# A change to a kernel

A Trainium2 kernel in raw Bass. Each change is traced through the code before it is run; then its result is given, and at the end why.

## The inputs

From the reference program:

~~~python
D_MODEL = 1024
BATCH = 1
SEQ = 1024
DEPTH = 1
N_MEM = 256
HEAD_DIM = 64
MIX_WIDTH = D_MODEL
NSA_HEADS = (MIX_WIDTH // 2) // HEAD_DIM
NSA_KV_GROUPS = 2
NSA_HPG = NSA_HEADS // NSA_KV_GROUPS
NSA_WIDTH = NSA_HEADS * HEAD_DIM
NSA_KV_WIDTH = NSA_KV_GROUPS * HEAD_DIM
CMP_BLOCK = 32
CMP_STRIDE = 16
CMP_HIDDEN = 2 * HEAD_DIM
SEL_BLOCK = 64
SEL_TOPK = 8
WINDOW = 512
Q_BLOCK = 128
RET_HEADS = (MIX_WIDTH - NSA_WIDTH) // HEAD_DIM
RET_WIDTH = RET_HEADS * HEAD_DIM
RET_CHUNK = 128
ROPE_BASE = 10000.0
PROJ_WIDTH = NSA_WIDTH + 6 * NSA_KV_WIDTH + 3 * NSA_HEADS + 4 * RET_WIDTH
PROJ_SPLIT_POINTS = (NSA_WIDTH, NSA_WIDTH + 6 * NSA_KV_WIDTH,
                     NSA_WIDTH + 6 * NSA_KV_WIDTH + 3 * NSA_HEADS)
MEM_HEADS = 4
MEM_WIDTH = MEM_HEADS * HEAD_DIM
N_GROUPS = 4
EXPERTS_PER_GROUP = 8
N_EXPERTS = N_GROUPS * EXPERTS_PER_GROUP
TOP_K_IN_GROUP = 2
EXPERT_FF = D_MODEL // 4
MOE_BLOCK = 128
EPS = 1e-6
NEG_INF = -1e30
FORCE_SCORE = 1e9
~~~

The reference program's inputs, by name, type and shape:

~~~text
x: float32 [1, 1024, 1024]
mem: float32 [1, 256, 1024]
mix_norm: float32 [1, 1024]
w_in: float32 [1, 1024, 3352]
nsa_q_norm: float32 [1, 64]
nsa_kcmp_norm: float32 [1, 64]
nsa_ksel_norm: float32 [1, 64]
nsa_kwin_norm: float32 [1, 64]
cmp_pos_k: float32 [1, 32, 64]
cmp_pos_v: float32 [1, 32, 64]
cmp_k_w1: float32 [1, 2048, 128]
cmp_k_w2: float32 [1, 128, 64]
cmp_v_w1: float32 [1, 2048, 128]
cmp_v_w2: float32 [1, 128, 64]
nsa_out_norm: float32 [1, 512]
ret_out_norm: float32 [1, 512]
w_out: float32 [1, 1024, 1024]
mem_x_norm: float32 [1, 1024]
mem_kv_norm: float32 [1, 1024]
mem_wq: float32 [1, 1024, 256]
mem_wkv: float32 [1, 1024, 512]
mem_q_norm: float32 [1, 64]
mem_k_norm: float32 [1, 64]
mem_wo: float32 [1, 256, 1024]
ffn_norm: float32 [1, 1024]
router_group_w: float32 [1, 1024, 4]
router_group_b: float32 [1, 4]
router_expert_w: float32 [1, 4, 1024, 8]
router_expert_b: float32 [1, 4, 8]
exp_w_gate: float32 [1, 32, 1024, 256]
exp_w_up: float32 [1, 32, 1024, 256]
exp_w_down: float32 [1, 32, 256, 1024]
~~~

## The kernel

This version passes the check below. Parts that the changes do not touch are left out, as marked.

~~~python
from contextlib import ExitStack
import numpy as np
import concourse.bass as bass
from concourse import mybir
F32 = mybir.dt.float32
F32R = mybir.dt.float32r
BF16 = mybir.dt.bfloat16
I32 = mybir.dt.int32
ALU = mybir.AluOpType
ACT = mybir.ActivationFunctionType
AX = mybir.AxisListType
P = 128
D = 1024
S = 1024
KT = D // P
NT = S // P
HD = 64
NH = 8
# ... lines 19 to 21 left out
NMEM = 256
MH = 4
NC = 64
NCR = 63
CB = 32
CS = 16
NSEL = 16
NE = 32
# ... lines 30 to 35 stand in the diff
EPS = 1e-6
CHUNKS = [(1304, 512), (1816, 512), (2328, 512), (0, 512), (512, 512), (1024, 280), (2840, 512)]
RQ, RK, RV, Q, KV1, KV2, RG = range(7)
def pack(items):
    at, places = 0, {}
# ... lines 41 to 48 left out
                    ("place", 1), ("tile", 16), ("item", 48), ("thr4", 4)])
class Chain:
    def __init__(self, eng, sem, base=0):
        self.eng, self.sem, self.base, self.n = eng, sem, base, 0
    def __call__(self, ins):
        ins.then_inc(self.sem, 1)
        self.n += 1
        self.eng.wait_ge(self.sem, self.base + self.n)
# ... lines 57 to 59 left out
def phase_semaphores(nc, m):
    def take(name):
        m.taken.append(nc.alloc_semaphore(name=name))
        return m.taken[-1]
    return take
def bc(ap, shape):
    return ap.to_broadcast(shape)
def heads(ap, n=NH):
    return ap.rearrange("p (h d) -> p h d", h=n)
def phase_project(nc, m, io):
    with ExitStack() as st:
        sem = phase_semaphores(nc, m)
        sb = lambda n, s, d=F32: st.enter_context(nc.sbuf_tensor(n, s, d))
        ps = lambda n: st.enter_context(nc.psum_tensor(n, [P, 512], F32))
# ... lines 74 to 98 left out
        yp, sp_ = ps("yp"), ps("stp")
# ... lines 100 to 106 left out
        w, at = {}, 0
# ... lines 108 to 115 left out
        with nc.Block() as block:
            @block.sync
            def _(sp):
# ... lines 119 to 163 left out
            def _(act):
# ... lines 165 to 196 left out
                def body(i, last):
# ... lines 198 to 232 left out
            def _(pool):
# ... lines 234 to 242 left out
                def split(i):
                    pool.wait_ge(s["evac"], 5 * i + 5)
                    for b, t in enumerate((m.ksT, m.kwT)):
                        nc.gpsimd.tensor_copy(t[:, :, bass.ts(i, P)], kt[:, b]).then_inc(s["split"], 1)
                        pool.wait_ge(s["split"], 4 * i + 2 * b + 1)
                        nc.gpsimd.tensor_tensor(t[HD:P, :, bass.ts(i, P)], kt[HD:P, b], t[HD:P, :, bass.ts(i, P)],
                                                ALU.subtract).then_inc(s["split"], 1)
                        pool.wait_ge(s["split"], 4 * i + 2 * b + 2)
                def body(i, last):
# ... lines 252 to 259 left out
                    nc.gpsimd.tensor_tensor(pw[:], stat[:], m.mhalf[:, 0:12], ALU.pow).then_inc(s["rs"], 1)
# ... lines 261 to 275 left out
            def _(dve):
# ... lines 277 to 290 left out
                def body(i, last):
# ... lines 292 to 314 left out
                    nc.vector.tensor_scalar(stat[:], stat[:], 1.0 / HD, EPS, ALU.mult, ALU.add).then_inc(s["ms"], 1)
# ... lines 316 to 360 left out
            def _(pe):
# ... lines 362 to 389 left out
                def body(i):
# ... lines 391 to 438 left out
def phase_keys(nc, m, io):
    T = 2
    with ExitStack() as st:
        sem = phase_semaphores(nc, m)
        sb = lambda n, s, d=F32: st.enter_context(nc.sbuf_tensor(n, s, d))
        ps = lambda n: st.enter_context(nc.psum_tensor(n, [P, 512], F32))
# ... lines 445 to 452 left out
        spare = m.arena[:, 2 * m.slot_size:]
        wkv = spare[:, 0:KT * 512].rearrange("p (k n) -> p k n", k=KT)
        mem = spare[:, KT * 512:KT * 512 + T * D].rearrange("p (t d) -> p t d", t=T)
        hT = sb("memT", [P, KT, NMEM])
# ... lines 457 to 469 left out
        with nc.Block() as block:
            @block.sync
            def _(sp):
                sp.dma_start(mem, io["mem"].rearrange("(t p) d -> p t d", p=P)).then_inc(s["mem_in"], 16)
                sp.dma_start(gmem[:], io["g_memkv"]).then_inc(s["mem_in"], 16)
                sp.dma_start(wkv, io["mem_wkv"].rearrange("(k p) n -> p k n", p=P)).then_inc(s["wkv_in"], 16)
                sp.dma_start(m.middle[:], io["middle"]).then_inc(s["late_in"], 16)
                sp.dma_start(m.gout[:], io["g_out"][:, 0:512]).then_inc(s["late_in"], 16)
                for e in range(2):
                    load_expert(sp, m, io, e, e)
            @block.scalar
            def _(act):
# ... lines 482 to 519 left out
            def _(pool):
                pool.wait_ge(s["mms"], 1)
                nc.gpsimd.tensor_tensor(mpw[:, 0:T], mstat[:, T:2 * T], m.mhalf[:, 0:T], ALU.pow).then_inc(s["mrs"], 1)
                for t in range(T):
                    pool.wait_ge(s["kraw"], t + 1)
                    nc.gpsimd.tensor_copy(m.vm[:, t], kv[:, t, 256:512])
                pool.wait_ge(s["mms"], 2)
                nc.gpsimd.tensor_tensor(mpw[:], mstat[:], m.mhalf[:, 0:4 * T], ALU.pow).then_inc(s["mrs"], 1)
                pool.wait_ge(s["ms"], 1)
                nc.gpsimd.tensor_tensor(pw[0:NCR], stat[0:NCR], m.mhalf[0:NCR, 0:2], ALU.pow).then_inc(s["rs"], 1)
            @block.vector
            def _(dve):
# ... lines 532 to 586 left out
                nc.vector.tensor_scalar(stat[0:NCR], stat[0:NCR], 1.0 / HD, EPS, ALU.mult, ALU.add).then_inc(s["ms"], 1)
# ... lines 588 to 595 left out
            def _(pe):
# ... lines 597 to 647 left out
def phase_select(nc, m, io):
    with ExitStack() as st:
        sem = phase_semaphores(nc, m)
        sb = lambda n, s, d=F32: st.enter_context(nc.sbuf_tensor(n, s, d))
        ps = lambda n: st.enter_context(nc.psum_tensor(n, [P, 512], F32))
# ... lines 653 to 669 left out
        with nc.Block() as block:
            @block.sync
            def _(sp):
                for i in range(NT):
                    sp.dma_start(qT[:, i, :], m.q_d[i]).then_inc(qs[i], 16)
                sp.dma_start(m.w_out, io["w_out"].rearrange("(k p) n -> p k n", p=P)).then_inc(m.w_out_in, 16)
                sp.dma_start(m.wq, io["mem_wq"].rearrange("(k p) n -> p k n", p=P)).then_inc(m.w_out_in, 16)
                sp.dma_start(m.wo, io["mem_wo"].rearrange("(k p) n -> p k n", p=P)).then_inc(m.w_out_in, 16)
                for i in range(NT):
                    sp.wait_ge(s["taken"], i + 1)
                    if i:
                        sp.wait_ge(s["kept"], 16 * i)
                    sp.dma_start(m.oc_d[i * P:(i + 1) * P, 0:512], ocmp[i % 2][:]).then_inc(s["kept"], 16)
                sp.wait_ge(s["kept"], 16 * NT)
            @block.tensor
            def _(pe):
# ... lines 686 to 737 left out
            def _(act):
# ... lines 739 to 770 left out
            def _(dve):
# ... lines 772 to 801 left out
                nc.vector.memset(m.notselT[:], 0.0).then_inc(s["cleared"], 1)
# ... lines 803 to 815 left out
def phase_attend(nc, m, io):
    units = list(attention_units())
    before = list(m.taken)
    with ExitStack() as st:
        sem = phase_semaphores(nc, m)
        sb = lambda n, s, d=F32: st.enter_context(nc.sbuf_tensor(n, s, d))
# ... lines 822 to 824 left out
        probs = [sb(f"ap{b}", [P, S]) for b in range(2)]
        pT = [sb(f"apT{b}", [P, NT, P]) for b in range(2)]
        nmax = sb("anm", [P, 4])
# ... lines 828 to 830 left out
        stat, pw = sb("astat", [P, 8]), sb("apw", [P, 8])
        sc = [st.enter_context(nc.psum_tensor(f"asc{b}", [P, S], F32)) for b in range(2)]
# ... lines 833 to 839 stand in the diff
        first_piece = [0]
        for p in pieces:
# ... lines 842 to 845 left out
        with nc.Block() as block:
            @block.sync
            def _(sp):
                def store(i):
                    sp.wait_ge(s["out"], i + 1)
                    sp.dma_start(ocv[i, :, 0:512], out[:]).then_inc(s["oout"], 16)
                for i in range(NT):
                    if i:
                        sp.wait_ge(s["qsplit"], 2 * i)
                    for parity in range(2):
                        for half in range(2):
                            sp.dma_start(qT[HD * half:HD * half + HD, :, parity, :],
                                         m.q_d[i, HD * parity:HD * parity + HD, :].rearrange("p (a q) -> p a q", a=4)
                                         ).then_inc(s["q_in"], 16)
# ... lines 860 to 874 stand in the diff
                    i, h, branch, k0, n = units[u]
                    if u % PER == 0:
                        pe.wait_ge(s["qsplit"], 2 * (i + 1))
                    if u >= 2:
                        pe.wait_ge(s["expd"], u - 1)
# ... lines 880 to 899 left out
                    last.then_inc(s["scored"], 1)
                def turn(u):
                    pe.wait_ge(s["expd"], u + 1)
                    for j, (k, n) in enumerate(pieces[u]):
                        f = first_piece[u] + j
                        if f >= 2:
                            pe.wait_ge((s["evac0"], s["evac1"])[f % 2], f // 2)
# ... lines 907 to 909 left out
                        last.then_inc(s["turned"], 1)
                def values(u):
# ... lines 912 to 915 left out
                    pe.wait_ge(s["evac0"], (f + 1) // 2)
                    pe.wait_ge(s["evac1"], f // 2)
# ... lines 918 to 941 left out
            def _(act):
                def softmax(u):
                    i, h, branch, _, n = units[u]
                    act.wait_ge(s["nmax"], u + 1)
                    if u >= 2:
                        act.wait_ge(s["turned"], first_piece[u - 1])
                    if h == 0 and i >= 2:
                        act.wait_ge(s["rs"], i - 1)
                    nc.scalar.activation(probs[u % 2][:, 0:n * P], sc[u % 2][:, 0:n * P], ACT.Exp,
                                         bias=nmax[:, u % 4:u % 4 + 1],
                                         accum_out=den[i % 2][:, branch * NH + h:branch * NH + h + 1]
                                                 ).then_inc(s["expd"], 1)
                act.wait_ge(s["q_in"], 64)
                nc.scalar.activation(qhi[0][:], qT[:].rearrange("p a b q -> p (a b) q"), ACT.Copy).then_inc(s["qsplit"], 1)
                for u in range(U + 2):
                    if u < U:
                        softmax(u)
                    if u >= 2:
                        evacuate(act, lambda o, a: nc.scalar.activation(o, a, ACT.Copy), u - 2, 0, s["evac0"])
            @block.gpsimd
            def _(pool):
                def split(i):
                    pool.wait_ge(s["q_in"], 64 * (i + 1))
                    if i >= 2:
                        pool.wait_ge(s["scored"], PER * (i - 1))
                    q = qT[:].rearrange("p a b q -> p (a b) q")
                    nc.gpsimd.tensor_copy(qhi[i % 2][:], q).then_inc(s["qsplit"], 1)
                    pool.wait_ge(s["qsplit"], 2 * i + 1)
                    nc.gpsimd.tensor_tensor(qlo[i % 2][:], q, qhi[i % 2][:], ALU.subtract).then_inc(s["qsplit"], 1)
                split(1)
                for i in range(NT):
                    if i + 2 < NT:
                        split(i + 2)
                    pool.wait_ge(s["ms"], i + 1)
                    nc.gpsimd.tensor_tensor(pw[:], stat[:], m.mhalf[:, 0:8], ALU.pow).then_inc(s["rs"], 1)
            @block.vector
            def _(dve):
# ... lines 979 to 984 left out
                def gates(i):
# ... lines 986 to 992 left out
                    nc.vector.tensor_tensor(heads(t1[:]), heads(ov[0][:]), bc(w[b][:, 0:8].unsqueeze(2), [P, NH, HD]),
                                            ALU.mult).then_inc(s["read"], 1)
                    nc.vector.tensor_tensor(heads(t2[:]), heads(ov[1][:]), bc(w[b][:, 8:16].unsqueeze(2), [P, NH, HD]),
                                            ALU.mult).then_inc(s["read"], 1)
                STEPS = 6
                def finish(i, step):
                    b = i % 2
                    g3 = m.gate[:, i * 24:(i + 1) * 24].rearrange("p (h c) -> p c h", c=3)
                    if step == 1:
                        dve.wait_ge(s["read"], 2 * i + 2)
# ... lines 1003 to 1011 left out
                    elif step == 4:
                        done(nc.vector.tensor_reduce(stat[:], heads(t2[:]), AX.X, ALU.add))
                        nc.vector.tensor_scalar(stat[:], stat[:], 1.0 / HD, EPS, ALU.mult,
                                                ALU.add).then_inc(s["ms"], 1)
                    elif step == 5:
                        dve.wait_ge(s["rs"], i + 1)
                        done(nc.vector.tensor_tensor(heads(t1[:]), heads(t1[:]), bc(pw[:].unsqueeze(2), [P, NH, HD]),
                                                     ALU.mult))
                    else:
                        if i:
                            dve.wait_ge(s["oout"], 16 * i)
                        nc.vector.tensor_tensor(out[:], t1[:], m.gout[:], ALU.mult).then_inc(s["out"], 1)
                        dve.wait_ge(s["out"], i + 1)
                dve.wait_ge(s["qsplit"], 1)
                nc.vector.tensor_tensor(qlo[0][:], qT[:].rearrange("p a b q -> p (a b) q"), qhi[0][:],
                                        ALU.subtract).then_inc(s["qsplit"], 1)
                for u in range(U + 3 + STEPS):
                    if u < U:
                        maximum(u)
                    if 2 <= u < U + 2:
                        evacuate(dve, lambda o, a: nc.vector.tensor_copy(o, a), u - 2, 1, s["evac1"])
                    i, since = divmod(u - 2, PER)
                    if i >= 1 and since == 0:
                        gates(i - 1)
                    elif i >= 1 and since <= STEPS:
                        finish(i - 1, since)
# ... lines 1038 to 1044 stand in the diff
        for X, t in step:
            use[X, t] = f
            f += TURNS[X]
    with ExitStack() as st:
        sem = phase_semaphores(nc, m)
        sb = lambda n, s, d=F32: st.enter_context(nc.sbuf_tensor(n, s, d))
        ps = lambda n, w=512: st.enter_context(nc.psum_tensor(n, [P, w], F32))
# ... lines 1052 to 1058 left out
        qraw, qn, q2, om = [sb("x" + n, [P, 256]) for n in "qraw qn q2 om".split()]
        turned_to = {X: sb("xT" + X, [P, n, P]) for X, n in dict(A=8, B=8, C=2, D=8, E=2, F=8).items()}
        nm, den, rden, stq, pwq = [sb("x" + n, [P, 4]) for n in "nm den rden stq pwq".split()]
        ssA, msA, rsA, ssE, msE, rsE = [sb("x" + n, [P, 1]) for n in "ssA msA rsA ssE msE rsE".split()]
        sc = ps("xsc", 1024)
        tp = [ps("xtp0"), ps("xtp1")]
        pj = [ps("xpj0"), ps("xpj1")]
# ... lines 1066 to 1072 stand in the diff
        hv = m.h_d.rearrange("(t p) d -> t p d", p=P)
        with nc.Block() as block:
            @block.sync
            def _(sp):
                def load(t):
                    if t >= 2:
                        sp.wait_ge(s["turned"], use["A", t - 2] + 2)
                    sp.dma_start(o[t % 2][:], ocv[t]).then_inc(o_in[t % 2], 16)
                    sp.dma_start(m.x1[:, t, :], xv[t]).then_inc(o_in[t % 2], 16)
# ... lines 1082 to 1086 left out
                sp.dma_start(m.late[:], io["late"]).then_inc(s["late_in"], 16)
                for step in range(1, len(steps)):
                    if step < NT:
                        load(step)
                    t = step - AGE["E"]
# ... lines 1092 to 1103 stand in the diff
                def turn(X, t):
                    f = use[X, t]
                    src = dict(A=lambda k: o[t % 2][:, k * P:(k + 1) * P], B=lambda k: h1[:, k * P:(k + 1) * P],
                               C=lambda k: qn[:, k * P:(k + 1) * P],
                               D=lambda k: pr[:].rearrange("p h c -> p (h c)")[:, k * P:(k + 1) * P],
                               E=lambda k: om[:, k * P:(k + 1) * P], F=lambda k: h3[:, k * P:(k + 1) * P])[X]
                    if X == "A":
                        pe.wait_ge(o_in[t % 2], 32 * (t // 2 + 1))
                    else:
                        ready, n = dict(B=(s["h1"], 1), C=(s["qn"], 1), D=(s["expd"], MH), E=(s["om"], 1), F=(s["h3"], 1))[X]
                        pe.wait_ge(ready, n * (t + 1))
                    for j in range(TURNS[X]):
# ... lines 1116 to 1120 left out
                        last.then_inc(s["turned"], 1)
# ... lines 1122 to 1126 left out
                def product(X, t):
                    pe.wait_ge(s["evac"], use[X, t] + TURNS[X])
                    if X in "AE":
                        first, second = (t, max(0, t - AGE["E"] + 1)) if X == "A" else (min(NT, t + AGE["E"]), t)
                        if first:
                            pe.wait_ge(s["x1"], 2 * first)
                        if second:
                            pe.wait_ge(s["x2"], 2 * second)
# ... lines 1135 to 1137 left out
                    elif X == "B":
# ... lines 1139 to 1141 left out
                        if f_before:
                            pe.wait_ge(s["lg"], min(NT, f_before))
# ... lines 1144 to 1174 left out
            def _(act):
# ... lines 1176 to 1221 left out
            def _(pool):
                for step in steps:
                    for X, t in step:
                        if X in "ABE":
                            ms, rs, a, b, n = dict(A=(s["msA"], s["rsA"], msA, rsA, 1), B=(s["msB"], s["rsB"], stq, pwq, 4),
                                                   E=(s["msE"], s["rsE"], msE, rsE, 1))[X]
                            pool.wait_ge(ms, t + 1)
                            nc.gpsimd.tensor_tensor(b[:], a[:], m.mhalf[:, 0:n], ALU.pow).then_inc(rs, 1)
            @block.vector
            def _(dve):
# ... lines 1232 to 1243 left out
                def choose(t):
# ... lines 1245 to 1247 left out
                    G, E = m.lg[:, t, 0:4], m.lg[:, t, 4:36].rearrange("p (g e) -> p e g", g=4)
# ... lines 1249 to 1255 left out
                def work(X, t):
# ... lines 1257 to 1283 left out
                    elif X == "D":
                        dve.wait_ge(s["mmD"], t + 1)
                        if t:
                            dve.wait_ge(s["turned"], use["E", t - 1] + 1)
                        nc.vector.tensor_tensor(heads(om[:], MH), heads(ov[:, 0:256], MH),
                                                bc(rden[:].unsqueeze(2), [P, MH, HD]), ALU.mult).then_inc(s["om"], 1)
                    elif X == "E":
                        residual(t, s["mmE"], s["x2"])
                        dve.wait_ge(s["sqE"], t + 1)
                        nc.vector.tensor_scalar(msE[:], ssE[:], 1.0 / D, EPS, ALU.mult, ALU.add).then_inc(s["msE"], 1)
                        dve.wait_ge(s["w_in"], 64)
                        dve.wait_ge(s["rsE"], t + 1)
                        if t:
                            dve.wait_ge(s["turned"], use["F", t - 1] + 2)
# ... lines 1298 to 1301 left out
                    elif X == "F":
                        dve.wait_ge(s["mmF"], t + 1)
                        nc.vector.tensor_tensor(m.lg[:, t, :], qb[:, 0:36], br[:], ALU.add).then_inc(s["lg"], 1)
                for step in steps:
                    for X, t in step:
                        if X == "D":
                            dve.wait_ge(s["expd"], MH * (t + 1))
# ... lines 1309 to 1317 left out
def phase_route(nc, m, io):
    with ExitStack() as st:
        sem = phase_semaphores(nc, m)
        sb = lambda n, s, d=F32: st.enter_context(nc.sbuf_tensor(n, s, d))
        ps = lambda n, w=512: st.enter_context(nc.psum_tensor(n, [P, w], F32))
        gs, d = m.gexp, m.dexp
        hot = sb("rhot", [P, 2, NT, NE])
        both = sb("rboth", [P, NT, NE])
        runs = sb("rruns", [P, NT + 1, NE])
        posf, prod = sb("rposf", [P, NT, NE]), sb("rprod", [P, 2, NT, NE])
# ... lines 1328 to 1335 stand in the diff
        s = {n: sem("r_" + n) for n in "gs d both counted rhot ihot mapped chain".split()}
        PART = NT // 2
        flat = lambda t: t[:].rearrange("p k t -> p (k t)")
        with nc.Block() as block:
            @block.scalar
            def _(act):
                act.wait_ge(s["gs"], 1)
                nc.scalar.activation(gs[:], gs[:], ACT.Exp)
                act.wait_ge(s["d"], 1)
                nc.scalar.activation(d[:], d[:], ACT.Exp)
            @block.tensor
            def _(pe):
                pe.wait_ge(s["both"], 1)
                rows = both[:].rearrange("p t e -> p (t e)")
                nc.tensor.matmul(pp[:, 0:256], m.c("before"), rows, start=True, stop=True)
                nc.tensor.matmul(tot[:, 0:256], m.c("ones"), rows, start=True, stop=True).then_inc(s["counted"], 1)
                pe.wait_ge(s["ihot"], 2)
                for n in range(2 * NT):
                    pe.wait_ge(s["rhot"], n // PART + 1)
                    last = nc.tensor.matmul(rm[:, 0:2 * MAXI], rhot[:, n, :], ihot[:, n].rearrange("p a i -> p (a i)"),
                                            start=n == 0, stop=n == 2 * NT - 1)
                last.then_inc(s["mapped"], 1)
            @block.vector
            def _(dve):
                done = Chain(dve, s["chain"])
                tt, ts, red = nc.vector.tensor_tensor, nc.vector.tensor_scalar, nc.vector.tensor_reduce
# ... lines 1362 to 1366 left out
                tt(gs[:], m.lg[:, :, 0:4], bc(m.gmax[:].unsqueeze(2), [P, NT, 4]), ALU.subtract).then_inc(s["gs"], 1)
                tt(d[:], m.top[:, 1], m.top[:, 0], ALU.subtract).then_inc(s["d"], 1)
# ... lines 1369 to 1395 left out
                done(tt(hits[:], bc(m.c("item").unsqueeze(1), [P, 2 * NT, MAXI]),
                        bc(flat(item).unsqueeze(2), [P, 2 * NT, MAXI]), ALU.is_equal))
                tt(ihot[:, :, 0], hits[:], bc(m.c("place").unsqueeze(2), [P, 2 * NT, MAXI]),
                   ALU.mult).then_inc(s["ihot"], 1)
                tt(ihot[:, :, 1], hits[:], bc(m.c("tile").unsqueeze(2), [P, 2 * NT, MAXI]),
                   ALU.mult).then_inc(s["ihot"], 1)
                for b in range(2 * NT // PART):
# ... lines 1403 to 1409 stand in the diff
                        bc(m.c("item")[:, 0:16].unsqueeze(2), [P, 16, NE]), ALU.is_le))
                done(red(small[:, 0:16], pairs, AX.X, ALU.add))
                done(ts(m.experts[:, NE:MAXI], small[:, 0:16], float(NE - 1), None, ALU.min))
# ... lines 1413 to 1463 stand in the diff
                def gather(b, k, first=False):
                    if not first:
                        pool.wait_ge(s["turned"], 2 * (4 * b + k - 1))
# ... lines 1467 to 1483 stand in the diff
                with eng.Fori(1, last_round + 1) as b:
                    body(b)
                return last_round
            @block.tensor
            def _(pe):
                def turn_x(b, k):
                    pe.wait_ge(got[k % 2], 32 * b + 16 * (k // 2) + 16)
                    for j in range(2):
                        for c in range(4):
                            last = nc.tensor.transpose(tp[j][:, c * P:(c + 1) * P],
                                                       xg[k % 2][:, (4 * j + c) * P:(4 * j + c + 1) * P],
                                                       m.c("ident"))
# ... lines 1496 to 1503 stand in the diff
                                                    m.down[k][:, c, 512 * half:512 * half + 512],
                                                    start=c == 0, stop=c == 1)
                    last.then_inc(s["down"], 1)
                def body(b):
                    for k in range(SLOTS):
                        n = 4 * b + k
                        pe.wait_ge(s["xT0"], n + 1)
                        pe.wait_ge(s["xT1"], n + 1)
                        pe.wait_ge(m.w_sem[k], 48 * b + 48)
                        for c in range(KT):
# ... lines 1514 to 1519 stand in the diff
                        elif not isinstance(b, int):
                            down(b - 1, 3)
                        pe.wait_ge(s["h"], n + 1)
                        for c in range(2):
# ... lines 1524 to 1537 stand in the diff
                     tp[half][:].rearrange("p (k q) -> p k q", k=4)).then_inc(sem_, 1)
            @block.scalar
            def _(act):
                copy = lambda o, a: nc.scalar.activation(o, a, ACT.Copy)
                def body(b):
                    for k in range(SLOTS):
                        n = 4 * b + k
# ... lines 1545 to 1559 stand in the diff
                def body(b):
                    for k in range(SLOTS):
                        n = 4 * b + k
                        dve.wait_ge(s["silu"], n + 1)
# ... lines 1564 to 1620 stand in the diff
        sem = lambda n: st.enter_context(nc.semaphore(n))
        m = Memory()
        dram = lambda n, s: nc.dram_tensor(n, s, F32, kind="Internal").ap()
# ... lines 1624 to 1630 stand in the diff
        m.mhalf = sb("mhalf", [P, 16])
        m.qgain, m.mqgain = sb("qgain", [P, 1]), sb("mqgain", [P, 1])
        m.kmT, m.vm = sb("kmT", [P, 2, 2, NMEM]), sb("vm", [P, 2, 256])
        m.w1_in, m.w2_in = [sem("w1_k_in"), sem("w1_v_in")], sem("w2_in")
        m.w_out_in = sem("w_out_in")
        m.w_sem = [sem(f"w_sem{k}") for k in range(SLOTS)]
# ... lines 1637 to 1642 left out
        W = KT * 2 * FF + 2 * D
        m.slot_size = W
        slot = lambda k: m.arena[:, k * W:(k + 1) * W]
        m.gateup = [slot(k)[:, 0:KT * 2 * FF].rearrange("p (k f) -> p k f", k=KT) for k in range(SLOTS)]
        m.down = [slot(k)[:, KT * 2 * FF:W].rearrange("p (k d) -> p k d", k=2) for k in range(SLOTS)]
# ... lines 1648 to 1650 left out
        m.w_out = upper[:, 0:KT * D].rearrange("p (k n) -> p k n", k=KT)
# ... lines 1652 to 1670 left out
            phase_attend(nc, m, io)
        m.late = sb("late", [P, NLATE])
        m.x1 = sb("x1", [P, NT, D])
# ... lines 1674 to 1687 stand in the diff
    i = np.arange(P)
    t[:, at("ident")] = np.eye(P)
    t[:, at("tri")] = i[None, :] >= i[:, None]
    lg = np.log1p(-2.0 ** (-5.0 - np.arange(NH)))
    own = np.equal.outer(i // HD, i // HD)
    decay = np.exp(P * lg).reshape(4, 2)[:, i // HD]
    t[:, at("gammac")] = (own[:, None, :] * decay[None]).reshape(P, -1)
    return t
def middle_tables():
    t = np.zeros((P, NMIDDLE), np.float32)
    at = lambda n: slice(MIDDLE[n][0], MIDDLE[n][0] + MIDDLE[n][1])
    i = np.arange(P)
    tok = np.arange(NT)[None, :] * P + i[:, None]
# ... lines 1701 to 1712 left out
    ov = np.minimum(c0[None] + CB, s0[:, None] + HD) - np.maximum(c0[None], s0[:, None])
# ... lines 1714 to 1718 left out
def late_tables():
    t = np.zeros((P, NLATE), np.float32)
    at = lambda n: slice(LATE[n][0], LATE[n][0] + LATE[n][1])
    i = np.arange(P)
    t[:, at("before")] = i[:, None] < i[None, :]
    t[:, at("ones")] = 1.0
    t[:, at("iota")] = i[None, :]
# ... lines 1726 to 1732 stand in the diff
    return t
def rope_tables():
    half = HD // 2
    inv = 10000.0 ** (-np.arange(half, dtype=np.float32) / half)
    ang = (np.arange(S, dtype=np.float32)[:, None] * inv[None, :].astype(np.float32)).astype(np.float64)
    lg = np.log1p(-2.0 ** (-5.0 - np.arange(NH)))
    place = (np.arange(S) % P + 1.0)[:, None, None]
    up, down = np.exp(place * lg[None, :, None]), np.exp(-place * lg[None, :, None]) * HD ** -0.5
    parts = [f(ang)[:, None, :] * w for w in (up, down) for f in (np.cos, np.sin)]
    return np.concatenate([p.reshape(S, NH * half) for p in parts], axis=1).astype(np.float32)
def kernel(**inputs):
# ... lines 1744 to 1746 left out
    rows = lambda v: np.ascontiguousarray(np.broadcast_to(v.reshape(1, -1), (P, v.size)))
# ... lines 1748 to 1771 left out
    io = {n: nc.dram_tensor("in_" + n, v.shape, mybir.dt.from_np(v.dtype), kind="ExternalInput").ap()
                            for n, v in arrays.items()}
# ... lines 1774 to 1777 left out
~~~

## The check

Each version is built for the chip and then run in the instruction-level simulator with its race detector on. The run must end, and the outputs must be finite and agree with the reference within bounds. A version can fail by a data race, a semaphore race, a deadlock, NaN or inf, wrong values, a read of memory that it has not written, or a refusal by the build. The simulator fills memory that was never written with NaN and refuses most reads of bytes that still belong to an earlier tile. The race detector takes semaphore waits and drains, with what follows from them, as order. Queue order serves between TensorE's matmuls and transposes, except in the row-tile case below; on another engine it does not order a compute instruction's write after an earlier compute instruction's read, whatever the distance. It also counts as data races, when nothing orders them, two engines on one PSUM bank and 32-partition quadrant, reads included; two matmuls from different row tiles of one tiling mode into one bank and quadrant; and two Pool instructions in which different Q7 cores both read or both write the same 16 partitions, the cores being counted from each operand's start partition. A wait on an engine's compute instruction covers its earlier compute instructions. Most reads of SBUF or PSUM bytes last written under another tensor's name are refused, padding included.

## Change 1, to the kernel above

~~~diff
--- before.py
+++ after.py
@@ -30,6 +30,7 @@
 EG = 8
 FF = 256
 MAXI = 48
+NONE = 1 << 20
 SLOTS = 4
 MASKED = -1e30
 TAKEN = -3e38
@@ -833,7 +834,7 @@
         tp = [st.enter_context(nc.psum_tensor(f"atp{b}", [P, 512], F32)) for b in range(2)]
         ov = [st.enter_context(nc.psum_tensor(f"aov{b}", [P, 512], F32)) for b in range(2)]
         s = {n: sem("a_" + n) for n in (
-            "scored nmax expd turned evac0 evac1 valued read ms rs out oout chain q_in qsplit spare").split()}
+            "scored nmax expd turned evac0 evac1 valued read ms rs out oout chain q_in qsplit").split()}
         oc_in = [sem("a_oc0"), sem("a_oc1")]
         nc.clear_and_free_semaphores(before)
         pieces = [[(k, min(4, n - k)) for k in range(0, n, 4)] for _, _, _, _, n in units]
@@ -860,15 +861,9 @@
                     if i >= 2:
                         store(i - 2)
                     sp.dma_start(ocmp[i % 2][:], ocv[i, :, 0:512]).then_inc(oc_in[i % 2], 16)
-                    if i == NT - 1:
-                        sp.wait_ge(m.w_out_in, 48)
-                        spare = m.y_d.rearrange("(b k p) d -> b p k d", p=P, k=KT)
-                        for b in range(NE // KT, MAXI // KT):
-                            sp.dma_start(spare[b], m.w_out).then_inc(s["spare"], 16)
                 store(NT - 2)
                 store(NT - 1)
                 sp.wait_ge(s["oout"], 16 * NT)
-                sp.wait_ge(s["spare"], 32)
             @block.tensor
             def _(pe):
                 def scores(u):
@@ -1038,7 +1033,7 @@
 AGE = dict(A=0, B=1, C=2, D=3, E=4, F=5)
 ORDER = "EFDCBA"
 TURNS = dict(A=2, B=2, C=1, D=2, E=1, F=2)
-def phase_mix(nc, m, io):
+def phase_mix(nc, m, io, out):
     steps = [[(X, st - AGE[X]) for X in ORDER if 0 <= st - AGE[X] < NT] for st in range(NT + 5)]
     use, f = {}, 0
     for step in steps:
@@ -1066,7 +1061,8 @@
         qb, ov = ps("xqb"), ps("xov")
         s = {n: sem("x_" + n) for n in (
             "w_in turned evac mmA mmB mmC mmD mmE mmF x1 x2 sqA sqE msA msE msB rsA rsE rsB h1 h3 h3out qraw qn nmax "
-            "expd om lg chain late_in").split()}
+            "expd om lg chain late_in kept").split()}
+        av = out.rearrange("b (t p) d -> (b t) p d", p=P)
         o_in = [sem("x_o0"), sem("x_o1")]
         ocv = m.oc_d.rearrange("(t p) d -> t p d", p=P)
         xv = io["x"].rearrange("(t p) d -> t p d", p=P)
@@ -1092,12 +1088,15 @@
                     if 0 <= t < NT:
                         sp.wait_ge(s["h3"], t + 1)
                         sp.dma_start(hv[t], h3[:]).then_inc(s["h3out"], 16)
+                        sp.wait_ge(s["x2"], 2 * t + 2)
+                        sp.dma_start(av[t], m.x1[:, t, :]).then_inc(s["kept"], 16)
                     if step == NT - 1 + AGE["E"]:
                         sp.wait_ge(s["mmA"], 2 * NT)
                         load_expert(sp, m, io, 2, 2)
                         sp.wait_ge(s["mmE"], 2 * NT)
                         load_expert(sp, m, io, 3, 3)
                 sp.wait_ge(s["h3out"], 16 * NT)
+                sp.wait_ge(s["kept"], 16 * NT)
                 sp.wait_ge(s["late_in"], 16)
             @block.tensor
             def _(pe):
@@ -1328,8 +1327,8 @@
         over, ovend, ovst, ones = [sb("r" + n, [P, NE]) for n in "over ovend ovst one".split()]
         cmp_ = sb("rcmp", [P, NE, 16])
         pos, ov, ex, q, item, row = [sb("rt" + n, [P, 2, NT]) for n in "pos ov ex q item row".split()]
-        rhot = sb("rrh", [P, 2 * NT, P], BF16)
-        hits = sb("rhits", [P, 2 * NT, MAXI])
+        rhot, hits = m.rhot, m.hits
+        tok = sb("rtok", [P, MAXI])
         ihot = sb("rih", [P, 2 * NT, 2, MAXI], BF16)
         small = sb("rsmall", [P, 64])
         pp, tot, rm = ps("rpp"), ps("rtot"), ps("rrm")
@@ -1403,7 +1402,7 @@
                     c = slice(b * PART, (b + 1) * PART)
                     tt(rhot[:, c], bc(m.c("iota").unsqueeze(1), [P, PART, P]),
                        bc(flat(row)[:, c].unsqueeze(2), [P, PART, P]), ALU.is_equal).then_inc(s["rhot"], 1)
-                done(nc.vector.memset(m.rows[:], 0))
+                done(nc.vector.memset(m.rows[:], NONE))
                 done(nc.vector.tensor_copy(m.experts[:, 0:NE], m.c("eid")))
                 pairs = cmp_[:].rearrange("p a b -> p (a b)").rearrange("p (j e) -> p j e", j=16)
                 done(tt(pairs, bc(ovend[:].unsqueeze(1), [P, 16, NE]),
@@ -1413,51 +1412,50 @@
                 done(tt(small[:, 16:20], bc(ovend[:, NE - 1:NE], [P, 4]), m.c("thr4"), ALU.is_gt))
                 done(red(small[:, 20:21], small[:, 16:20], AX.X, ALU.add))
                 done(ts(m.rounds[:], small[:, 20:21], float(NE // SLOTS - 1), None, ALU.add))
-                done(nc.vector.scalar_tensor_tensor(m.slot[:], item[:], float(P), row[:], ALU.mult, ALU.add))
                 dve.wait_ge(s["mapped"], 1)
-                done(nc.vector.tensor_copy(hits[:, 0, :], rm[:, 0:MAXI]))
-                done(nc.vector.scalar_tensor_tensor(m.rows[:, 0:MAXI], rm[:, MAXI:2 * MAXI], float(P), hits[:, 0, :],
-                                                    ALU.mult, ALU.add))
-def phase_experts(nc, m, io):
+                done(nc.vector.tensor_copy(small[:, 0:MAXI], rm[:, 0:MAXI]))
+                done(nc.vector.scalar_tensor_tensor(tok[:], rm[:, MAXI:2 * MAXI], float(P), small[:, 0:MAXI], ALU.mult,
+                                                    ALU.add))
+                done(ts(small[:, 0:MAXI], tok[:], 0.0, float(NONE + 1), ALU.is_equal, ALU.mult))
+                done(nc.vector.scalar_tensor_tensor(m.rows[:, 0:MAXI], tok[:], -1.0, small[:, 0:MAXI], ALU.add, ALU.add))
+def phase_experts(nc, m, io, out):
     with ExitStack() as st:
         sem = phase_semaphores(nc, m)
         sb = lambda n, s, d=F32: st.enter_context(nc.sbuf_tensor(n, s, d))
         ps = lambda n, w=512: st.enter_context(nc.psum_tensor(n, [P, w], F32))
         idx = [sb(f"eidx{k}", [P, 1], I32) for k in range(SLOTS)]
-        mark = sb("emark", [P, 1], I32)
+        mark, ymark, bmark = [sb(n, [P, 1], I32) for n in "emark eymark ebmark".split()]
         xg = [sb(f"exg{b}", [P, D]) for b in range(2)]
         xT = [sb(f"exT{b}", [P, KT, P]) for b in range(2)]
         sg = [sb(f"esg{b}", [P, FF]) for b in range(2)]
         h = [sb(f"eh{b}", [P, FF]) for b in range(2)]
         hT = sb("ehT", [P, 2, P])
         y = [sb(f"ey{b}", [P, D]) for b in range(2)]
+        whot = sb("ewh", [P, 2 * NT, 3, MAXI], BF16)
+        gw, rec = [sb("e" + n, [P, NT]) for n in ("gw", "rec")]
+        wts, left = [sb("e" + n, [P, 2, NT]) for n in ("wts", "left")]
+        part = [sb(f"epart{j}", [P, 2, NT], BF16) for j in range(3)]
+        maps, wrow = sb("emaps", [P, 3, MAXI]), sb("ewrow", [P, MAXI])
         tp = [ps("etp0"), ps("etp1")]
         gu = [ps("egu0"), ps("egu1")]
         th = ps("eth")
         yp = [ps("eyp0"), ps("eyp1")]
+        wm = ps("ewm")
         s = {n: sem("e_" + n) for n in (
-            "idx turned xT0 xT1 gated silu h hturned hT down y0 y1 mark").split()}
+            "idx turned xT0 xT1 gated silu h hturned hT down y mark ymark bmark chain whot weighed cleared back kept").split()}
         got = [sem("e_g0"), sem("e_g1")]
-        kept = [sem("e_k0"), sem("e_k1")]
-        yv = m.y_d.rearrange("(n p) d -> n p d", p=P)
+        rows_out = out.rearrange("b s d -> (b s) d")
         def rounds(eng):
             return eng.value_load(m.rounds[0:1, 0:1], min_val=NE // SLOTS - 1, max_val=MAXI // SLOTS - 1)
         with nc.Block() as block:
             @block.sync
             def _(sp):
                 last_round = rounds(sp)
-                def store(b, k):
-                    sp.wait_ge(s["y0"], 4 * b + k + 1)
-                    sp.wait_ge(s["y1"], 4 * b + k + 1)
-                    sp.dma_start(yv[4 * b + k], y[k % 2][:]).then_inc(kept[k % 2], 16)
                 with sp.Fori(0, last_round) as b:
                     for k in range(SLOTS):
                         e = sp.value_load(m.experts[0:1, bass.ds(4 * b + 4 + k, 1)], min_val=0, max_val=NE - 1)
                         sp.wait_ge(s["down"], 4 * b + k + 1)
                         load_expert(sp, m, io, e, k)
-                        store(b, k)
-                for k in range(SLOTS):
-                    store(last_round, k)
             @block.gpsimd
             def _(pool):
                 last_round = rounds(pool)
@@ -1467,17 +1465,45 @@
                     nc.gpsimd.tensor_copy(idx[k][:], m.rows[:, bass.ds(4 * b + k, 1)]).then_inc(s["idx"], 1)
                     pool.wait_ge(s["idx"], 4 * b + k + 1)
                     nc.gpsimd.tensor_tensor(mark[:], idx[k][:], idx[k][:], ALU.add).then_inc(s["mark"], 1)
-                    nc.gpsimd.indirect_dma_start(xg[k % 2][:], None, m.h_d, bass.IndirectOffsetOnAxis(idx[k][:], 0)
-                                                 ).then_inc(got[k % 2], 16)
+                    nc.gpsimd.indirect_dma_start(xg[k % 2][:], None, m.h_d, bass.IndirectOffsetOnAxis(idx[k][:], 0),
+                                                 bounds_check=S - 1, oob_is_err=False).then_inc(got[k % 2], 16)
+                def ahead(b, k):
+                    gather(b + (k + 3) // 4, (k + 3) % 4)
+                def add(b, k):
+                    pool.wait_ge(s["y"], 4 * b + k + 1)
+                    pool.wait_ge(s["ymark"], 4 * b + k)
+                    nc.gpsimd.tensor_tensor(ymark[:], idx[k][:], idx[k][:], ALU.add).then_inc(s["ymark"], 1)
+                    nc.gpsimd.indirect_dma_start(rows_out, bass.IndirectOffsetOnAxis(idx[k][:], 0), y[k % 2][:], None,
+                                                 bounds_check=S - 1, oob_is_err=False).then_inc(s["kept"], 16)
+                def bring(b, k, first=False):
+                    if not first:
+                        pool.wait_ge(s["kept"], 64 * b + 16 * k)
+                        pool.wait_ge(s["bmark"], 4 * b + k)
+                    nc.gpsimd.tensor_tensor(bmark[:], idx[k][:], idx[k][:], ALU.add).then_inc(s["bmark"], 1)
+                    nc.gpsimd.indirect_dma_start(y[k % 2][:], None, rows_out, bass.IndirectOffsetOnAxis(idx[k][:], 0),
+                                                 bounds_check=S - 1, oob_is_err=False).then_inc(s["back"], 16)
+                pool.wait_ge(s["cleared"], 4)
+                gather(0, 0, True)
+                gather(0, 1, True)
+                bring(0, 0, True)
+                gather(0, 2)
                 for k in range(SLOTS):
-                    gather(0, k, k < 2)
-                with pool.Fori(1, last_round + 1) as b:
+                    ahead(0, k)
+                    add(0, k)
+                    bring((k + 1) // 4, (k + 1) % 4)
+                with pool.Fori(1, last_round) as b:
                     for k in range(SLOTS):
-                        gather(b, k)
-                gather(last_round + 1, 0)
+                        ahead(b, k)
+                        add(b, k)
+                        bring(b + (k + 1) // 4, (k + 1) % 4)
+                for k in range(SLOTS):
+                    if k < 2:
+                        ahead(last_round, k)
+                    add(last_round, k)
+                    if k < 3:
+                        bring(last_round, k + 1)
                 pool.wait_ge(got[0], 32 * last_round + 48)
-                for p in range(2):
-                    pool.wait_ge(kept[p], 32 * last_round + 32)
+                pool.wait_ge(s["kept"], 64 * last_round + 64)
             def over_rounds(eng, body):
                 last_round = rounds(eng)
                 body(0)
@@ -1496,8 +1522,7 @@
                         last.then_inc(s["turned"], 1)
                 def down(b, k):
                     pe.wait_ge(s["hT"], 4 * b + k + 1)
-                    pe.wait_ge(s["y0"], 4 * b + k)
-                    pe.wait_ge(s["y1"], 4 * b + k)
+                    pe.wait_ge(s["y"], 4 * b + k)
                     for half in range(2):
                         for c in range(2):
                             last = nc.tensor.matmul(yp[half][:], hT[:, c, :],
@@ -1514,6 +1539,8 @@
                             last = nc.tensor.matmul(gu[k % 2][:], xT[k % 2][:, c, :], m.gateup[k][:, c, :],
                                                     start=c == 0, stop=c == KT - 1)
                         last.then_inc(s["gated"], 1)
+                        if isinstance(b, int) and k == 0:
+                            weigh()
                         turn_x(b + 1 if k == 3 else b, (k + 1) % 4)
                         if k:
                             down(b, k - 1)
@@ -1524,14 +1551,15 @@
                             last = nc.tensor.transpose(th[:, c * P:(c + 1) * P], h[k % 2][:, c * P:(c + 1) * P],
                                                        m.c("ident"))
                         last.then_inc(s["hturned"], 1)
+                def weigh():
+                    pe.wait_ge(s["whot"], 3)
+                    for n in range(2 * NT):
+                        last = nc.tensor.matmul(wm[:, 0:3 * MAXI], m.rhot[:, n, :],
+                                                whot[:, n].rearrange("p a i -> p (a i)"), start=n == 0, stop=n == 2 * NT - 1)
+                    last.then_inc(s["weighed"], 1)
                 turn_x(0, 0)
                 last_round = over_rounds(pe, body)
                 down(last_round, 3)
-            def keep_y(eng, half, copy, b, k, sem_):
-                eng.wait_ge(s["down"], 4 * b + k + 1)
-                if not (isinstance(b, int) and b == 0 and k < 2):
-                    eng.wait_ge(kept[k % 2], 32 * b + 16 * (k // 2))
-                copy(y[k % 2][:, 512 * half:512 * half + 512], yp[half][:]).then_inc(sem_, 1)
             def take_x(eng, half, copy, b, k, sem_):
                 eng.wait_ge(s["turned"], 2 * (4 * b + k) + half + 1)
                 copy(xT[k % 2][:, 4 * half:4 * half + 4, :],
@@ -1545,15 +1573,10 @@
                         act.wait_ge(s["gated"], n + 1)
                         nc.scalar.activation(sg[k % 2][:], gu[k % 2][:, 0:FF], ACT.Silu).then_inc(s["silu"], 1)
                         take_x(act, 0, copy, b + 1 if k == 3 else b, (k + 1) % 4, s["xT0"])
-                        if k:
-                            keep_y(act, 0, copy, b, k - 1, s["y0"])
-                        elif not isinstance(b, int):
-                            keep_y(act, 0, copy, b - 1, 3, s["y0"])
                         act.wait_ge(s["hturned"], n + 1)
                         copy(hT[:], th[:, 0:2 * P].rearrange("p (k q) -> p k q", k=2)).then_inc(s["hT"], 1)
                 take_x(act, 0, copy, 0, 0, s["xT0"])
-                last_round = over_rounds(act, body)
-                keep_y(act, 0, copy, last_round, 3, s["y0"])
+                over_rounds(act, body)
             @block.vector
             def _(dve):
                 copy = lambda o, a: nc.vector.tensor_copy(o, a)
@@ -1564,57 +1587,49 @@
                         nc.vector.tensor_tensor(h[k % 2][:], sg[k % 2][:], gu[k % 2][:, FF:2 * FF],
                                                 ALU.mult).then_inc(s["h"], 1)
                         take_x(dve, 1, copy, b + 1 if k == 3 else b, (k + 1) % 4, s["xT1"])
+                        if isinstance(b, int) and k == 0:
+                            row_weights()
                         if k:
-                            keep_y(dve, 1, copy, b, k - 1, s["y1"])
+                            add_y(b, k - 1)
                         elif not isinstance(b, int):
-                            keep_y(dve, 1, copy, b - 1, 3, s["y1"])
+                            add_y(b - 1, 3)
+                def add_y(b, k):
+                    dve.wait_ge(s["down"], 4 * b + k + 1)
+                    dve.wait_ge(s["back"], 64 * b + 16 * k + 16)
+                    for half in range(2):
+                        c = slice(512 * half, 512 * half + 512)
+                        last = nc.vector.scalar_tensor_tensor(y[k % 2][:, c], yp[half][:], wrow[:, bass.ds(4 * b + k, 1)],
+                                                              y[k % 2][:, c], ALU.mult, ALU.add)
+                    last.then_inc(s["y"], 1)
+                def token_weights():
+                    done(nc.vector.tensor_reduce(gw[:], m.gexp[:], AX.X, ALU.add))
+                    done(nc.vector.reciprocal(gw[:], gw[:]))
+                    done(nc.vector.tensor_scalar(rec[:], m.dexp[:], 1.0, None, ALU.add))
+                    done(nc.vector.reciprocal(rec[:], rec[:]))
+                    done(nc.vector.tensor_tensor(wts[:, 0, :], gw[:], rec[:], ALU.mult))
+                    done(nc.vector.tensor_tensor(wts[:, 1, :], wts[:, 0, :], m.dexp[:], ALU.mult))
+                    done(nc.vector.tensor_copy(part[0][:], wts[:]))
+                    done(nc.vector.tensor_tensor(left[:], wts[:], part[0][:], ALU.subtract))
+                    done(nc.vector.tensor_copy(part[1][:], left[:]))
+                    done(nc.vector.tensor_tensor(left[:], left[:], part[1][:], ALU.subtract))
+                    done(nc.vector.tensor_copy(part[2][:], left[:]))
+                    for j in range(3):
+                        nc.vector.tensor_tensor(whot[:, :, j], m.hits[:],
+                                                bc(part[j][:].rearrange("p k t -> p (k t)").unsqueeze(2), [P, 2 * NT, MAXI]),
+                                                ALU.mult).then_inc(s["whot"], 1)
+                def row_weights():
+                    dve.wait_ge(s["weighed"], 1)
+                    done(nc.vector.tensor_copy(maps[:], wm[:, 0:3 * MAXI].rearrange("p (a i) -> p a i", a=3)))
+                    done(nc.vector.tensor_tensor(maps[:, 0, :], maps[:, 0, :], maps[:, 1, :], ALU.add))
+                    done(nc.vector.tensor_tensor(wrow[:], maps[:, 0, :], maps[:, 2, :], ALU.add))
+                done = Chain(dve, s["chain"])
+                for b in range(2):
+                    nc.vector.memset(xg[b][:], 0.0).then_inc(s["cleared"], 1)
+                    nc.vector.memset(y[b][:], 0.0).then_inc(s["cleared"], 1)
+                token_weights()
                 take_x(dve, 1, copy, 0, 0, s["xT1"])
                 last_round = over_rounds(dve, body)
-                keep_y(dve, 1, copy, last_round, 3, s["y1"])
-def phase_combine(nc, m, io, out):
-    with ExitStack() as st:
-        sem = phase_semaphores(nc, m)
-        NB = 8
-        y = [st.enter_context(nc.sbuf_tensor(f"gy{b}", [P, D], F32)) for b in range(NB)]
-        idx = st.enter_context(nc.sbuf_tensor("gidx", [P, 2, NT], I32))
-        got = [sem(f"g_g{b}") for b in range(NB)]
-        gw, rec = [st.enter_context(nc.sbuf_tensor("g" + n, [P, NT], F32)) for n in ("w", "rec")]
-        added, gone, ready, chain = sem("g_added"), sem("g_out"), sem("g_idx"), sem("g_chain")
-        with nc.Block() as block:
-            @block.gpsimd
-            def _(pool):
-                pool.wait_ge(ready, 1)
-                for n in range(2 * NT):
-                    t, k = divmod(n, 2)
-                    if n >= NB:
-                        pool.wait_ge(added, n - NB + 1)
-                    nc.gpsimd.indirect_dma_start(y[n % NB][:], None, m.y_d,
-                                                 bass.IndirectOffsetOnAxis(idx[:, k, t:t + 1], 0)
-                                                         ).then_inc(got[n % NB], 16)
-            @block.vector
-            def _(dve):
-                nc.vector.tensor_copy(idx[:], m.slot[:]).then_inc(ready, 1)
-                done = Chain(dve, chain)
-                done(nc.vector.tensor_reduce(gw[:], m.gexp[:], AX.X, ALU.add))
-                done(nc.vector.reciprocal(gw[:], gw[:]))
-                done(nc.vector.tensor_scalar(rec[:], m.dexp[:], 1.0, None, ALU.add))
-                done(nc.vector.reciprocal(rec[:], rec[:]))
-                done(nc.vector.tensor_tensor(m.wts[:, 0, :], gw[:], rec[:], ALU.mult))
-                done(nc.vector.tensor_tensor(m.wts[:, 1, :], m.wts[:, 0, :], m.dexp[:], ALU.mult))
-                for n in range(2 * NT):
-                    t, k = divmod(n, 2)
-                    dve.wait_ge(got[n % NB], 16 * (n // NB) + 16)
-                    if k:
-                        dve.wait_ge(added, n)
-                    nc.vector.scalar_tensor_tensor(m.x1[:, t, :], y[n % NB][:], m.wts[:, k, t:t + 1], m.x1[:, t, :],
-                                                   ALU.mult, ALU.add).then_inc(added, 1)
-            @block.sync
-            def _(sp):
-                ov = out.rearrange("b (t p) d -> (b t) p d", p=P)
-                for t in range(NT):
-                    sp.wait_ge(added, 2 * t + 2)
-                    sp.dma_start(ov[t], m.x1[:, t, :]).then_inc(gone, 16)
-                sp.wait_ge(gone, 16 * NT)
+                add_y(last_round, 3)
 def build(nc, io, out):
     with ExitStack() as st:
         sb = lambda n, s, d=F32: st.enter_context(nc.sbuf_tensor(n, s, d))
@@ -1624,7 +1639,6 @@
         m.q_d = dram("q_d", [NT, P, 512])
         m.oc_d = dram("oc_d", [S, D])
         m.h_d = dram("h_d", [S, D])
-        m.y_d = dram("y_d", [MAXI * P, D])
         m.arena = sb("arena", [P, KT * PROJ])
         m.early = sb("early", [P, NEARLY])
         m.gcol = sb("gcol", [P, 8])
@@ -1674,14 +1688,13 @@
         m.lg = sb("lg", [P, NT, 36])
         m.gmax, m.ghot, m.top = sb("gmax", [P, NT]), sb("ghot", [P, NT, 4]), sb("top", [P, 2, NT])
         m.ehot = sb("ehot", [P, 2, NT, EG])
-        phase_mix(nc, m, io)
+        phase_mix(nc, m, io, out)
         m.gexp, m.dexp = sb("gexp", [P, NT, 4]), sb("dexp", [P, NT])
-        m.wts, m.slot = sb("wts", [P, 2, NT]), sb("slot", [P, 2, NT])
+        m.rhot, m.hits = sb("rrh", [P, 2 * NT, P], BF16), sb("rhits", [P, 2 * NT, MAXI])
         m.experts, m.rounds = sb("experts", [P, MAXI], I32), sb("rounds", [P, 1], I32)
         m.rows = sb("rows", [P, MAXI + SLOTS], I32)
         phase_route(nc, m, io)
-        phase_experts(nc, m, io)
-        phase_combine(nc, m, io, out)
+        phase_experts(nc, m, io, out)
 def early_tables():
     t = np.zeros((P, NEARLY), np.float32)
     at = lambda n: slice(EARLY[n][0], EARLY[n][0] + EARLY[n][1])
@@ -1726,7 +1739,7 @@
     t[:, at("thr")] = P * np.arange(16)[None, :]
     t[:, at("eid")] = np.arange(NE)[None, :]
     t[:, at("pref8")] = 8 - np.arange(8)[None, :]
-    t[:, at("place")] = i[:, None]
+    t[:, at("place")] = i[:, None] + 1
     t[:, at("tile")] = np.arange(2 * NT)[None, :] % NT
     t[:, at("item")] = np.arange(MAXI)[None, :]
     t[:, at("thr4")] = SLOTS * np.arange(4)[None, :]
~~~

### Trace

1. The diff, in order.
- Attend: drops the `spare` semaphore, the stores into `y_d` and `wait_ge(m.w_out_in, 48)`.
- Mix: takes `out`; stores `m.x1[:, t, :]` to `av[t]`, counted by `kept`.
- Route: `rhot` and `hits` become `m.rhot` and `m.hits`; `tok` is new; `m.rows` is filled with NONE and computed from place + 1; `m.slot` is dropped.
- Experts: bounded gathers, `bring` and `add` on Pool, `add_y` on VectorE in place of `keep_y`, weights through PSUM `wm` into `wrow`; one `y` count; tiles `whot`, `part`, `maps`.
- Combine, `m.y_d`, `m.wts` go. Table `place` becomes i + 1.

2. Attend. Does the lost wait on `w_out_in` leave mix reading unloaded weights? The waits in mix around `product` are partly left out, so this cannot be settled here. The semaphore is allocated in `build`, outlives its phase and has three loads posted on it. Nothing printed shows a missing wait. `y_d` has no reader left.

3. Mix store. SP waits `h3 >= t+1`, then `x2 >= 2*t+2`. The E work calls `residual(t, mmE, x2)` before h3, so the second wait is met already and cannot block. For t=0 it needs 2, for t=7 it needs 16. x1[:, t] is not changed after E in the printed lines. The end waits for 128 = 8 stores, so all of `out` holds x1 before experts starts.

4. Rows. An occupied cell gives rm place = p+1, tile = t, so tok = 128t+p+1. Token 0 gives 1, never 0. An empty cell gives 0, then small = 1048577 and rows = -1+1048577 = 1048576. Token 1023 gives 1023. All are exact in fp32, and place up to 128 is exact in bf16. `small` is 64 wide; columns 0:48 are rewritten after `m.experts` and `m.rounds` have been produced under `done`. Columns 48 to 51 stay NONE from the memset. `hits` is no longer overwritten in row 0, which the new reader needs.

5. Weights. `whot[:, n, j]` = hits times part j, with flat index k*8+t on both sides. `weigh` waits `whot` 3, and 16 matmuls put 144 columns in `wm`. Banks: tp 2, gu 2, th 1, yp 2, wm 1 = 8, exactly the eight the Trainium skill gives for PSUM. Three bf16 parts recover the fp32 weight closely. Each (row, item) cell has one token, so no sums mix. `row_weights` copies PSUM to SBUF under the chain. Each add there has at most one PSUM input, in fact none. `wrow` is finished before `add_y(0,0)` at k=1. Could body(0) lock? PE: gated, weigh, turn_x(1). VectorE: `token_weights` precedes take_x(0), so `whot` is already 3; take_x(1) waits turned 4, after weigh. No cycle.

6. Pool trips, tile number n = 4b+k. Prologue: gathers 0, 1, bring 0, gather 2 (turned 2, from turn_x(0)). Trip 0: gather 3 waits turned 4; add 0 waits y 1; bring 1 waits kept 16, bmark 1. Trip n: gather n+3 waits 2(n+2), the transposes of tile n+1, freeing `xg[(n+3)%2]`. PE issues turn_x(n+1) in body n before down(n-1), and gather n+1 was issued two trips earlier. add_y(n-1) sits in body n and needs down(n-1) and bring(n-1), both issued. Last trips, last_round = L: k=0 gathers 4L+3, k=1 gathers 4L+4, then none. Even tiles 0..4L+4 are 2L+3 gathers, 32L+48, the final wait. Adds: 4L+4, 64L+64. Both agree. Index 4L+4 is at most 48, below 52; `wrow` is read at most at 47.

7. Shared semaphores. Can `back` or `kept` be filled by a neighbouring DMA? bring n+1 follows kept 16(n+1), which follows y n+1, which follows back 16n+16. So one of each is in flight. `got[p]` holds one gather per parity, since the next waits for the transpose of the previous. No partial count deceives a wait.

8. Output rows. Scatter n and bring n+1 can touch the same token; the Trainium skill says only the full completion count orders dependent DMAs. `pool.wait_ge(s["kept"], 16(n+1))` is that count. Within one scatter, the cells belong to one expert, so real rows are unique, and NONE exceeds 1023 and is skipped. `y[n%2]` is refilled by bring n+2 after kept 16(n+2). `down(n)` waits y n before overwriting yp; the increment sits on the second half, covering the first.

9. NaN through skipped rows? `xg` and `y` are memset by VectorE, and Pool waits `cleared` 4. Later, skipped rows keep finite stale data. `wrow` is 0 there and they are not scattered.

10. Index reuse. Gather n+3 overwrites idx[(n-1)%4]. Its earlier readers are: mark, gather n-1, bmark n-1, bring n-1, ymark n-1, scatter n-1. The wait `idx >= n+3` in the previous trip covers all up to bring n-1. Are ymark n-1 and scatter n-1 covered? Between them and the overwrite stands `kept >= 16n`, which scatter n-1 completes. Scatter is a Pool instruction queued after ymark n-1, and a wait on an engine's compute instruction covers its earlier compute instructions. That closes it, provided a Pool-issued DMA counts so; the Trainium skill says its descriptors are generated on the Q7 cores. For n=1: gather 4 writes idx[0] after kept 16.

11. Mark tiles. ymark n waits ymark n; bmark n waits bmark n; both match the counts of earlier calls.

12. Operands. `add_y` has one PSUM and one SBUF tensor, plus a [P,1] SBUF scalar at a register offset. Such an offset on a scalar pointer is new here; its bounds hold, and nothing printed forbids it. whot is 4608 bytes, rhot and hits 7168 more, while the removed combine phase held eight 4 KiB tiles; growth is small.

13. Removed waits. SP's weight reload still waits `down`. ScalarE loses `keep_y` altogether, and yp is read by VectorE alone, ordered by `down` and `y`. `m.x1` has no later reader.

14. Forecast. No fault follows from the printed lines. The riskiest new access is the overwrite of idx[(n-1)%4] after ymark and scatter n-1, closed by `pool.wait_ge(s["kept"], 64 * b + 16 * k)`. Remaining doubts are that coverage and the register-offset scalar. The version is expected to pass.

Verdict before the run: it passes the check (chance of passing: 70 in 100).

### Result

The version failed with a data race.

~~~text
RaceCondition: Single-core race (core 0)
WRITE(eidx0) without proper synchronization with prior op READ(eidx0) which is Pool instruction #152, but this WRITE is only synchronized with Pool instructions through #149.
Prior Instruction I-9216 :  PL TensorTensor wait:S[e_ymark]>=0 out=[dt.int32@eymark_set:[[1, 128], [1, 1]]] in=[dt.int32@eidx0_set:[[1, 128], [1, 1]], dt.int32@eidx0_set:[[1, 128], [1, 1]]] op=AluOpType.add  update:S[e_ymark]++1
Current Instruction I-9227 :  PL TensorCopy wait:S[e_turned]>=6 out=[dt.int32@eidx0_set:[[1, 128], [1, 1]]] in=[dt.int32@rows_set+4:[[52, 128], [1, 1]]]  update:S[e_idx]++1
  F
~~~

## Trying a fix

The write is gather 4's `tensor_copy` into `eidx0` (its wait is `turned` >= 6); the read is `ymark` of `add(0, 0)`, Pool #152. Trip 0 issues gather 3, then `add(0, 0)`, then `bring(0, 1)`. Gather 3's wait `idx` >= 4 covers Pool only through its own copy, which fits #149 and lies before #152. `bring(0, 1)` waits `kept` >= 16, a DMA completion, which does not cover the Pool compute read queued ahead of that DMA; its wait `bmark` >= 1 counts an earlier instruction. Step 10 named this pair but cleared it by `kept`. The added `tensor_tensor(ymark[:], idx[k][:], ...)` set it off. Gather n+3 must follow `ymark` n-1, so `ahead(b, k)` needs `ymark` >= 4b+k. The `mark` and `bmark` reads of that slot precede gather n+2, whose `idx` wait covers them.

~~~diff
--- before.py
+++ after.py
@@ -1469,4 +1469,5 @@
                                                  bounds_check=S - 1, oob_is_err=False).then_inc(got[k % 2], 16)
                 def ahead(b, k):
+                    pool.wait_ge(s["ymark"], 4 * b + k)
                     gather(b + (k + 3) // 4, (k + 3) % 4)
                 def add(b, k):
~~~

Before trip n exactly n `ymark` increments have been issued, all earlier in Pool's own queue, so the wait holds in the unrolled trip, the loop and the tail, and cannot deadlock. It orders every slot's last compute read before its overwrite. No space or count changes. The risk left is a fault after gather 4 that the race hid: the register-offset `wrow` scalar inside the loop, skipped rows in later tiles, or the final numerical comparison. Chance of passing: 85 in 100.

The patched version passed the check.

The passing run confirms that one wait in `ahead` closes the race and that no other fault stood behind it in the check; the patched version was not run on a chip. The patch cures the reported fault and keeps the whole change. It gives up only the freedom of the next gather to start before the last `ymark` completes. In `add`, the same wait is now redundant wherever `ahead(b, k)` precedes it; only the last two adds still need their own. No other printed place needs mending.

## Why change 1 failed

The deciding rule is the check's: off TensorE, queue order does not order a compute instruction's write after an earlier compute instruction's read. A completed Pool-issued DMA does not cover, for this checker, a compute instruction issued before it when no wait that covers that instruction and no drain stands between them.

Before the change the only Pool compute read of an index tile was `mark`, inside the gather itself. The copy of the following gather stood behind it in the queue, and that gather's wait on `idx` covered it before the slot came round again.

A chip would likely be unharmed. By the Trainium skill's GPSIMD page each core takes its own share of consecutive instructions in turn, and both operands start at partition 0. `ymark`'s data is also never used. The wait therefore likely serves the checker alone (chip not run).

The trace in hindsight. Step 10 reached the exact pair and closed it wrongly. It applied "a wait on an engine's compute instruction covers its earlier compute instructions" to a DMA that Pool issues, with the proviso that such a DMA counts. Step 14 named the same wait as the closing line and kept the coverage as a doubt.

The semaphore there is raised by the transfer: `.then_inc(s["kept"], 16)`. The scatter follows the `ymark` TensorTensor with no wait between them. By the Trainium skill's DMA page the SDMA engines finish independently and post the completion, so `kept` reports the transfer and not the earlier Q7 work.

The code also hinted at this: `add` waits for `ymark` separately before rewriting that tile, although `bring` had already passed its wait on `kept`. Step 11 matched the counts but did not ask which reads they cover at the overwrite. Step 10's claim that the `idx` wait covers the reads up to `bring` n-1 holds for the compute reads, `mark` and `bmark`. The index reads of the two DMAs, gather n-1 and `bring` n-1, are ordered instead by their completions, which `turned` and `y` carry back to Pool.

To carry over. When a change adds a compute read of a reused tile on an engine other than TensorE, check that the overwrite is ordered after that read. A wait, direct or through another engine, on a semaphore raised by that read or by a later compute instruction of its engine serves, and so does a drain.
